# A change to a kernel

A Trainium2 kernel in raw Bass. Each change is traced through the code before it is run; then its result is given, and at the end why.

## The inputs

From the reference program:

~~~python
D_MODEL = 1024
BATCH = 1
SEQ = 256
DEPTH = 4
N_MIXERS = 3
PLE_DIM = 256
D_FF = 2816
EPS = 1e-6
HG_HEADS = 8
HG_DK = D_MODEL // HG_HEADS
HG_DV = D_MODEL // HG_HEADS
HG_CHUNK = 64
ML_HEADS = 4
ML_DQK = D_MODEL // 2 // ML_HEADS
ML_DV = D_MODEL // ML_HEADS
ML_CHUNK = 64
ML_GATE_CAP = 15.0
SW_HEADS = 16
SW_KV_HEADS = 4
SW_GROUP = SW_HEADS // SW_KV_HEADS
SW_HD = 64
WINDOW = 128
SW_BLOCK = 128
N_A = (DEPTH + 2) // 3
N_B = (DEPTH + 1) // 3
N_C = DEPTH // 3
DEPTH_2 = 1
HEAD_DIM = 64
BRANCH_WIDTH = D_MODEL // 2
A_GROUPS = ((128, 1), (512, 4), (2048, 16))
A_HEADS = BRANCH_WIDTH // HEAD_DIM
B_HEADS = BRANCH_WIDTH // HEAD_DIM
B_KV_HEADS = B_HEADS // 4
M_HEADS = 4
M_HEAD_DIM = BRANCH_WIDTH // M_HEADS
N_MEM = 256
GRID_W = 64
ROPE_THETA = 10000.0
Q_BLOCK = 128
NORM_EPS = 1e-6
NEG_INF = -1e30
N_BRANCHES = 3
A_QKV = 3 * len(A_GROUPS) * A_HEADS * HEAD_DIM
B_Q = B_HEADS * HEAD_DIM
B_KV = B_KV_HEADS * HEAD_DIM
M_Q = M_HEADS * M_HEAD_DIM
def setup_inputs(seed=0):
    out = dict(first_inputs(seed))
    for name, value in second_inputs(seed + 1).items():
        if name != "x":
            out[name + "_2"] = value
    return out
def setup_inputs(seed=0):
    import zlib
    import numpy as np
    out = dict(_drawn_inputs(seed))
    spreads = {}
    factors = {'hg_g_norm': 3.362,
     'ml_norm': 6.156,
     'sw_q_norm': 8.0,
     'sw_k_norm': 8.0,
     'sw_sinks': 117.573,
     'b_merge_2': 3.172,
     'q_norm_2': 3.883,
     'k_norm_2': 14.668,
     'g_mem_2': 9.524,
     'w_br_a_2': 3.67,
     'g_post_2': 5.481}
    for name, (base, spread) in spreads.items():
        noise = np.random.default_rng([zlib.crc32(name.encode()), seed]).standard_normal(out[name].shape)
        drawn = base * np.exp(spread * noise) if base else spread * noise
        out[name] = __import__('jax').numpy.asarray(drawn.astype(out[name].dtype))
    for name, factor in factors.items():
        out[name] = (out[name] * factor).astype(out[name].dtype)
    return out
~~~

## The kernel

This version passes the check below. Parts that the changes do not touch are left out, as marked.

~~~python
from contextlib import ExitStack
import numpy as np
import concourse.bass as bass
from concourse import mybir
F32 = mybir.dt.float32
F32R = mybir.dt.float32r
U8 = mybir.dt.uint8
ALU = mybir.AluOpType
ACT = mybir.ActivationFunctionType
AX_X = mybir.AxisListType.X
P = 128
T = 256
# ... lines 13 to 29 left out
HD = 64
# ... lines 31 to 36 left out
UNIT = 2048
RAW = 4
SPLIT = 3
BANKS = 4
# ... lines 41 to 56 left out
    for kind, _ in phases:
# ... lines 58 to 79 left out
    for kind, layer in phases:
# ... lines 81 to 157 left out
S_MLN = S_HGN + 2
S_BIF = S_MLN + KC
# ... lines 160 to 189 left out
MASKED = 4
# ... lines 191 to 196 left out
def constants():
    p = np.arange(P)
    ident = np.eye(P, dtype=np.float32)
# ... lines 200 to 212 left out
    level = np.zeros((P, MASKED, HD), np.float32)
# ... lines 214 to 219 left out
    masked = window < 0
# ... lines 221 to 267 left out
def build(nc, phases, x_t, p_t, mem_t, weights, smalls_d, post_rows, c_common, c_levels, c_swa, c_second, out):
    begin = starts(phases)
    NU = begin[-1]["units"]
    with ExitStack() as ctx:
# ... lines 272 to 294 left out
        S = sb("scratch", [P, 18176])
        ps = ctx.enter_context(nc.psum_tensor("ps", [P, 8, 512], F32))
        eps = sb("eps", [P, 1])
        EPSB = eps[:, 0:1]
        ident, ones, halves, causal, rot, rot32 = (common[:, i * P:(i + 1) * P] for i in range(6))
# ... lines 300 to 303 left out
        def chunks(at, n, t=T):
# ... lines 305 to 312 left out
        weights_used = sem("weights_used")
# ... lines 314 to 349 left out
        def at(i, what):
            return begin[i].get(what, 0)
# ... lines 352 to 356 left out
        def bank(e, ring=BANKS):
            return ps[:, e % ring, :]
        def pair_of(e, ring=BANKS):
# ... lines 360 to 385 left out
        def next_gain(i):
            kind, layer = phases[i]
            if kind == "second":
                return S_GPRE
            place = {"hg": 1, "ml": 1, "sw": 1, "ple": 3}.get(kind)
            if place is None:
                place = 2 if i > 0 and phases[i - 1][0] in ("hg", "ml", "sw") else 0
# ... lines 393 to 395 left out
        FFN_T = [chunks(UNIT + T + 2 * T * i, 2) for i in range(2)]
# ... lines 397 to 400 left out
        HG_F, HG_Q, HG_K = (chunks(i * UNIT, KC) for i in range(3))
        HG_V = S[:, 3 * UNIT:4 * UNIT].rearrange("p (b f) -> p b f", b=TB)
        HG_PQ, HG_SUFFIX = S[:, 4 * UNIT:5 * UNIT], S[:, 2 * UNIT:3 * UNIT]
        HG_TOTAL = [S[:, 0:UNIT]] + [S[:, 6 * UNIT - 2 * UNIT // w:6 * UNIT - UNIT // w] for w in LEVELS[1:]]
        HG_AT = S[:, 6 * UNIT:7 * UNIT].rearrange("p (g t) -> p g t", t=P)
        HG_OFF = S[:, 7 * UNIT:7 * UNIT + 1024].rearrange("p (h t) -> p h t", t=P)
        HG_SQ, HG_RS, HG_GATE = chunks(5 * UNIT, KC), chunks(4 * UNIT, KC), chunks(0, KC)
        LEVELS_IN = S[:, 13056:13056 + MASKED * HD]
# ... lines 409 to 412 left out
        ML_H = chunks(3 * UNIT, KC)
        ML_W = S[:, 4 * UNIT:4 * UNIT + ML_HEADS * 384].rearrange("p (h t) -> p h t", t=384)
        ML_GUARD = chunks(5 * UNIT, 4)
# ... lines 416 to 436 left out
        SE_SQ = chunks(4 * UNIT, 6)
        SE_X = [chunks(12544 + i * 512, 2) for i in range(2)]
        SE_Z = chunks(13568, 2)
        SE_P, SE_PT = S[:, 14080:15104], S[:, 15104:16128]
        SE_GATE = SE_X
        SE_GATES = chunks(7936, KC)
# ... lines 443 to 460 left out
        def head_half(h):
            return slice((h % 2) * HD, (h % 2 + 1) * HD)
        def quad_groups(Q, K, V, pairs, window):
            out = []
            for quad in range(pairs):
                for n in range(TB):
                    k0 = P if window and n == 0 else 0
                    g = dict(slots=4, width=256, k0=k0, scale=HD ** -0.5, scores=[], values=[], quad=quad, n=n)
                    for hh in range(4):
# ... lines 470 to 472 left out
                        keys = slice(0, T - k0)
                        g["scores"].append((slot * 256 + k0, T - k0, Q[r, c, n * P:(n + 1) * P], K[r, quad // 2, keys]))
                        vs = [(V[:, (b * P - k0) // P, kv * HD:(kv + 1) * HD], 2 * slot + b) for b in range(k0 // P, 2)]
# ... lines 476 to 478 left out
        def memory_groups():
            out = []
            for n in range(TB):
                g = dict(slots=4, width=256, k0=0, scale=P ** -0.5, scores=[], values=[], n=n)
                for h in range(M_HEADS):
                    g["scores"].append((h * 256, 256, SE_QM[:, h, n * P:(n + 1) * P], SE_KM[:, h, :]))
                    vs = [(SE_VM[:, b, h * P:(h + 1) * P], 2 * h + b) for b in range(2)]
                    g["values"].append((slice(0, P), h * P, vs))
                out.append(g)
            return out
        def dilated_groups(half):
            out = []
            QA, KA, VA = SE_A[half]
            for hp in range(2):
                for n in range(TB):
                    g = dict(slots=2, width=512, k0=0, scale=HD ** -0.5, scores=[], values=[], masked=True, hp=hp, n=n)
                    own_block = slice(n * P, (n + 1) * P)
                    for a, col, keys in ((0, 0, slice(0, T)), (1, 256, own_block), (2, 384, own_block)):
# ... lines 497 to 499 left out
                    for h in range(2):
                        d = (2 * hp + h) * HD
                        vs = [(VA[:, b, a * 256 + d:a * 256 + d + HD], 4 * h + block_)
                              for a, b, block_ in ((0, 0, 0), (0, 1, 1), (1, n, 2), (2, n, 3))]
                        g["values"].append((head_half(h), 0, vs))
                    out.append(g)
            return out
        def level_bank(l):
            return 2 + (4 + 2 * l) % 6
        def upper(v, w):
            return v.rearrange("p (n a w) -> p n a w", a=2, w=w)[:, :, 1, :]
        def lower(v, w):
            return v.rearrange("p (n a w) -> p n a w", a=2, w=w)[:, :, 0, :]
        def new_sems(tag, names):
            return {n: sem(f"{tag}_{n}") for n in names.split()}
# ... lines 515 to 521 stand in the diff
                     }.get(kind, "")
            own.append(new_sems(f"{kind}{i}", names) if names else {})
        att = new_sems("att", ATT)
        def att_before(i, stage=0):
            g = 2 * SW_KV * sum(k == "sw" for k, _ in phases[:i])
            return g + sum((2, 4, 4, 4)[:stage])
        def memory_and_b():
            out = memory_groups() + quad_groups(SE_QB, SE_KB, SE_VB, 2, False)
            return out
        block = ctx.enter_context(nc.Block())
        @block.sync
        def _(sp):
# ... lines 534 to 549 left out
            for part in range(4):
                sp.wait_ge(out_ready, part + 1)
                b, cols = part % TB, slice(512 * (part // TB), 512 * (part // TB + 1))
# ... lines 553 to 555 left out
        def _(pool):
            def swap_halves(i):
                e0 = at(i, "banks")
                for r in range(12):
                    u = 9 + 9 * (r // 6) + r % 6
                    pool.wait_ge(bank_read, e0 + u + 5)
                    pool.wait_ge(own[i]["roped"], 3 + r)
                    v = SE_X[r % 6 % 2]
                    for a, b in ((0, 32), (32, 0), (64, 96), (96, 64)):
                        pool.dma_start(SE_Z[a:a + 32], v[b:b + 32]).then_inc(own[i]["swapped"], 16)
            pool.wait_ge(x_rest, 16)
            pool.dma_start(common[:], c_common).then_inc(consts_loaded, 16)
            pool.wait_ge(consts_loaded, 16)
            pool.wait_ge(x_updated, KC)
            pool.dma_start(LEVELS_IN, c_levels).then_inc(consts_loaded, 16)
            pool.dma_start(SE_CONST, c_second).then_inc(second_consts, 16)
            for i, (kind, layer) in enumerate(phases):
# ... lines 573 to 578 stand in the diff
                elif kind == "second":
                    pool.wait_ge(p_loaded, 16 * at(i, "ple"))
                    pool.wait_ge(x_updated, KC * max(i - 1, 1))
                    pool.dma_start(SE_MEM, mem_t).then_inc(p_loaded, 16)
                    swap_halves(i)
                    pool.wait_ge(own[i]["merged"], 1)
                    pool.dma_start(SE_POST, post_rows).then_inc(own[i]["post"], 16)
        @block.tensor
        def _(pe):
            def passes(w, a, k, wc, ac, w_first):
                for wp, ap in ((w_hi, a[0]), (w_lo, a[0]), (w_hi, a[1])):
# ... lines 590 to 592 left out
            def project(n, e, a, operand_ready=None, by=1, ring=BANKS, besides={}, order=range(KC)):
                pe.wait_ge(weights_split, n + 1)
                pe.wait_ge(bank_read, e + 1 + BANKS - ring)
                for place, k in enumerate(order):
                    if place in besides:
                        besides[place]()
                    if operand_ready:
                        pe.wait_ge(operand_ready[0], operand_ready[1] + place // by + 1)
                    for half in range(2):
                        wc = slice(k * 256 + half * P, k * 256 + (half + 1) * P)
                        for j, (l, r) in enumerate(passes(n % SPLIT, a, k, wc, slice(0, T), True)):
                            last = nc.tensor.matmul(bank(e, ring)[:, half * T:(half + 1) * T], l, r,
                                                    start=(place == 0 and j == 0 and half == 0),
                                                    stop=(place == KC - 1 and j == 2), skip_group_check=True)
                last.then_inc(weights_used, 1)
            def project_tokens(n, e, a, ring=BANKS, besides={}, operand_ready=None, second_bank=None, first_block=None):
                pe.wait_ge(weights_split, n + 1)
                pe.wait_ge(bank_read, e + 1 + BANKS - ring)
                for b in range(TB):
                    for k in range(KC):
                        if k % 2 == 0 and 4 * b + k // 2 in besides:
                            besides[4 * b + k // 2]()
                        if operand_ready and b == 0:
                            pe.wait_ge(operand_ready, k // 2 + 1)
                        wc = slice(k * 256, (k + 1) * 256)
                        for j, (l, r) in enumerate(passes(n % SPLIT, a, k, wc, slice(b * P, (b + 1) * P), False)):
                            o = bank(e, ring) if b == 0 or second_bank is None else ps[:, second_bank, :]
                            last = nc.tensor.matmul(o[:, b * T:(b + 1) * T], l, r,
                                                    start=(k == 0 and j == 0), stop=(k == KC - 1 and j == 2))
                    if b == 0 and first_block is not None:
                        last.then_inc(first_block, 1)
                last.then_inc(weights_used, 1)
            def rows(n, a, slot, first, last_unit, cleared=None, finished=None):
                pe.wait_ge(weights_split, n + 1)
                for c in range(KC):
                    if cleared and c % 2 == 0:
                        pe.wait_ge(cleared[0], cleared[1] + cleared[2] * (c // 2))
                    for k in range(2):
                        wc = slice(k * D_MODEL + c * P, k * D_MODEL + (c + 1) * P)
                        for j, (l, r) in enumerate(passes(n % SPLIT, a, slot + k, wc, slice(0, T), True)):
# ... lines 633 to 637 left out
                last.then_inc(weights_used, 1)
            def norm_sums(i):
# ... lines 640 to 644 left out
                if phases[i + 1:i + 2] == [("second", 0)]:
                    pe.wait_ge(own[i + 1]["memsum"], 1)
                    nc.tensor.matmul(norm_bank(i)[:, T:2 * T], ones, SE_MSUM, start=True,
                                     stop=True).then_inc(own[i + 1]["memsums"], 1)
# ... lines 649 to 659 left out
            def ffn(i):
                n0, e0, h0 = at(i, "units"), at(i, "banks"), at(i, "hidden")
                x0 = KC * i
                def up(j, operand_ready=None, parts=False):
# ... lines 664 to 666 left out
                    for k in range(KC):
# ... lines 668 to 671 left out
                        for half in range(2):
                            wc = slice(k * 256 + half * P, k * 256 + (half + 1) * P)
                            o = ps[:, up_bank(i, j) + half, :]
                            nc.tensor.matmul(o, w_hi[:, w, wc], both(XG[2][:, k]), start=(k == 0), stop=False,
                                             skip_group_check=True)
                            last = nc.tensor.matmul(o[:, T:2 * T], w_lo[:, w, wc], XG[0][:, k, :], start=False,
                                                    stop=(k == KC - 1), skip_group_check=True)
                    last.then_inc(weights_used, 1)
                def up_in_rows(j):
# ... lines 681 to 683 left out
                    for k in range(KC):
                        for half in range(2):
                            wc = slice(k * 256 + half * P, k * 256 + (half + 1) * P)
                            nc.tensor.matmul(ps[:, up_bank(i, j) + half, :], w_hi[:, w, wc], both(XG[2][:, k]),
                                             start=(k == 0), stop=False, skip_group_check=True)
                    pe.wait_ge(weights_split, n0 + j + 1)
                    for k in range(KC):
                        for half in range(2):
                            wc = slice(k * 256 + half * P, k * 256 + (half + 1) * P)
                            last = nc.tensor.matmul(ps[:, up_bank(i, j) + half, T:2 * T], w_lo[:, w, wc], XG[0][:, k, :],
                                                    start=False, stop=(k == KC - 1), skip_group_check=True)
                    last.then_inc(weights_used, 1)
# ... lines 696 to 708 left out
                def first_down():
# ... lines 710 to 712 left out
                    for c in sorted(range(KC), key=last_up):
                        pe.wait_ge(bank_read, e0 + last_up(c) + 5)
                        for k in range(2):
                            wc = slice(k * D_MODEL + c * P, k * D_MODEL + (c + 1) * P)
                            last = into(c, n % SPLIT, wc, k, start=(k == 0), folded=False)
                    last.then_inc(weights_used, 1)
                def down(d):
# ... lines 720 to 726 left out
                    for c in range(c0 // P, c0 // P + 4):
                        for k in range(4):
                            wc = slice(k * 512 + c % 4 * P, k * 512 + (c % 4 + 1) * P)
# ... lines 730 to 732 left out
                    last.then_inc(weights_used, 1)
# ... lines 734 to 745 left out
            def ple(i):
                n0, e0, x0 = at(i, "units"), at(i, "banks"), KC * i
# ... lines 748 to 750 left out
                project(n0 + 1, e0, XG, (xg_ready, x0), besides={6: lambda: norm_sums(i)}, order=arrival(i))
                project(n0 + 2, e0 + 1, XG)
                project(n0 + 3, e0 + 2, XG)
                pe.wait_ge(rstd_ready, i + 1)
                if phases[i + 1:i + 2] == [("second", 0)]:
                    pe.wait_ge(own[i + 1]["memrs"], 1)
                    project(n0 + 4, e0 + 3, XG)
# ... lines 758 to 761 left out
                for half in range(2):
                    if half:
                        pe.wait_ge(bank_read, e0 + 2 + 5)
                    for k in range(KC):
                        wc = slice(k * 256 + half * P, k * 256 + (half + 1) * P)
                        for j, (l, r) in enumerate(passes(n % SPLIT, XG, k, wc, slice(0, T), True)):
# ... lines 768 to 770 left out
                    last.then_inc(weights_used if half else ple_half, 1)
            def mixer_head(i):
                n0, e0 = at(i, "units"), at(i, "banks")
                project(n0, e0, XG, (xg_ready, KC * i), order=arrival(i))
                project(n0 + 1, e0 + 1, XG)
                norm_sums(i)
                project(n0 + 2, e0 + 2, XG)
                token_columns(i)
                project(n0 + 3, e0 + 3, XG)
            def w_out(i, n, e):
                for u in range(4):
                    project(n + u, e + u, MO, (mo_ready, 4 * rcols(i)) if u == 0 else None, by=2)
            def w_out_by_halves(i, n, e):
                ready = 4 * rcols(i)
                for part in range(2):
                    for u in range(2):
# ... lines 787 to 789 left out
                        for k in range(4 * part, 4 * part + 4):
                            if u == 0:
                                pe.wait_ge(mo_ready, ready + k // 2 + 1)
                            for half in range(2):
                                wc = slice(k * 256 + half * P, k * 256 + (half + 1) * P)
                                for j, (l, r) in enumerate(passes((n + u) % SPLIT, MO, k, wc, slice(0, T), True)):
# ... lines 796 to 798 left out
                        if part == 1:
                            last.then_inc(weights_used, 1)
                for u in range(2, 4):
                    project(n + u, e + u, MO)
            def hg(i):
                m = own[i]
                n0, e0 = at(i, "units"), at(i, "banks")
                mixer_head(i)
                for u in range(4, 8):
                    project(n0 + u, e0 + u, XG)
                def diagonal():
                    pe.wait_ge(bank_read, e0 + 8 + 4)
# ... lines 811 to 820 stand in the diff
                    if l in (1, 2):
                        pe.wait_ge(m["masked"], 1)
                    elif 3 <= l <= 6:
                        pe.wait_ge(m["masked"], l - 1)
                    for half in range(2):
                        pe.wait_ge(m["qk"], 2 * l + half + 1)
                        for g in range(8):
                            at_ = (8 * half + g) * P
                            queries = P if w == HD else HD
                            for t in range(P // queries):
                                own_half = slice(at_ + t * HD, at_ + t * HD + queries)
                                c = g * HD + t * queries // 2
                                o = ps[t * HD:(t + 1) * HD, level_bank(l) + half, c:c + queries // 2]
                                last = nc.tensor.matmul(o.rearrange("p (n w) -> p n w", w=w),
                                                        HG_SUFFIX[:, own_half.start:own_half.start + HD],
                                                        upper(HG_PQ[:, own_half], w), start=True, stop=True)
                        last.then_inc(m["level"], 1)
                def across():
                    l = len(LEVELS)
                    pe.wait_ge(m["copied"], 1)
                    for half in range(2):
                        pe.wait_ge(m["qk"], 2 * l + half + 1)
                        for h in range(4 * half, 4 * half + 4):
                            last = nc.tensor.matmul(ps[:, level_bank(l) + half, (h % 4) * P:(h % 4 + 1) * P],
                                                    HG_SUFFIX[:, h * T:h * T + P], HG_PQ[:, h * T + P:(h + 1) * T],
                                                    start=True, stop=True)
                        last.then_inc(m["level"], 1)
                def outputs():
                    pe.wait_ge(bank_read, e0 + 12 + 4)
                    pe.wait_ge(m["masked"], 1 + MASKED)
                    pe.wait_ge(m["copied"], len(LEVELS) - MASKED + 1)
                    for h in range(HG_HEADS):
                        o = ps[:, 4 + h // 2, (h % 2) * T:(h % 2 + 1) * T]
                        v = HG_V[:, :, h * P:(h + 1) * P]
                        nc.tensor.matmul(o[:, 0:P], v[:, 0, :], HG_AT[:, 2 * h, :], start=True, stop=True)
                        nc.tensor.matmul(o[:, P:T], v[:, 0, :], HG_OFF[:, h, :], start=True, stop=False)
                        last = nc.tensor.matmul(o[:, P:T], v[:, 1, :], HG_AT[:, 2 * h + 1, :], start=False, stop=True)
                        if h % 2:
                            last.then_inc(m["o"], 1)
                def square_sums(p):
                    if p >= 2:
                        pe.wait_ge(m["logs"], p - 1)
                    pe.wait_ge(m["sq"], p + 1)
                    for c in range(2):
                        last = nc.tensor.matmul(ps[:, 2 + p % 2, c * T:(c + 1) * T], ones, HG_SQ[:, 2 * p + c, :],
                                                start=True, stop=True)
                    last.then_inc(m["sums"], 1)
                def both_sums(p):
                    square_sums(p)
                    square_sums(p + 1)
                project_tokens(n0 + 8, e0 + 8, XG, ring=2)
                diagonal()
# ... lines 873 to 882 stand in the diff
                project(n0 + 15, e0 + 15, XG, ring=2)
                pe.wait_ge(m["logs"], 4)
                w_out_by_halves(i, n0 + 16, e0 + 16)
            def ml(i):
                m = own[i]
                n0, e0 = at(i, "units"), at(i, "banks")
                mixer_head(i)
                pe.wait_ge(m["wif"], 1)
                for k in range(KC):
                    last = nc.tensor.matmul(ps[0:GATES, 4, 0:T], tiny[:, 4 * k:4 * k + GATES], x[:, k, :],
                                            start=(k == 0), stop=(k == KC - 1))
                last.then_inc(m["gates"], 1)
                for u in range(4, 8):
                    project_tokens(n0 + u, e0 + u, XG)
                pe.wait_ge(m["row"], 1)
                for b in range(TB):
                    last = nc.tensor.matmul(ps[:, 4, 4 * b:4 * b + 4], ML_ROWS[0:4, 4, b * P:(b + 1) * P],
                                            ident[0:4, 0:4], start=True, stop=True)
# ... lines 901 to 931 left out
                for h in range(ML_HEADS):
                    pe.wait_ge(m["sq"], h + 1)
# ... lines 934 to 936 left out
                    if h % 2:
                        last.then_inc(m["sums"], 1)
                pe.wait_ge(m["h"], ML_HEADS)
                for u in range(8, 12):
                    project(n0 + u, e0 + u, XG)
                w_out(i, n0 + 12, e0 + 12)
            def group_steps(g0, groups):
# ... lines 944 to 952 left out
                def turn(g):
# ... lines 954 to 957 left out
                    for j in range(8):
                        last = nc.tensor.transpose(ps[:, 5 + j // 4, (j % 4) * P:(j % 4 + 1) * P],
                                                   SE_P[:, j * P:(j + 1) * P], ident)
# ... lines 961 to 975 left out
            def attention(g0, groups, bufs):
# ... lines 977 to 996 left out
                def turn(g):
# ... lines 998 to 1001 left out
                    for j in range(G["slots"] * G["width"] // P):
                        if (j * P) % 256 >= G["k0"]:
                            last = nc.tensor.transpose(ps[:, 4 + j // 4, (j % 4) * P:(j % 4 + 1) * P],
                                                       PR[g % len(PR)][:, j * P:(j + 1) * P], ident)
# ... lines 1006 to 1017 left out
            def sw(i):
                m = own[i]
                n0, e0 = at(i, "units"), at(i, "banks")
                def sums(p):
                    pe.wait_ge(m["sq"], p + 1)
                    nc.tensor.matmul(ps[:, 4 + p % 4, :], halves,
                                     SW_SQ[:, 2 * (p % 4):2 * (p % 4) + 2].rearrange("p c t -> p (c t)"),
                                     start=True, stop=True).then_inc(m["sums"], 1)
                mixer_head(i)
                for p in range(4):
                    sums(p)
# ... lines 1029 to 1033 left out
                def first_scores():
                    pe.wait_ge(m["rs"], 4)
# ... lines 1036 to 1047 left out
                def w_out_part(u, chunks_):
# ... lines 1049 to 1061 left out
                    if chunks_[-1] == KC - 1:
                        last.then_inc(weights_used, 1)
# ... lines 1064 to 1076 left out
            def second(i):
# ... lines 1078 to 1095 left out
                def b_sums():
                    for p in range(3):
                        pe.wait_ge(m["sq"], p + 1)
                        n = SE_B[p].shape[1]
                        nc.tensor.matmul(ps[:, 5 + p, 0:n * T], halves, flat(SE_SQ[:, 2 * p:2 * p + n]),
                                         start=True, stop=True).then_inc(m["sums"], 1)
# ... lines 1102 to 1171 left out
            for i, (kind, _) in enumerate(phases):
                XG, MO = operands(i)
                {"ffn": ffn, "ple": ple, "hg": hg, "ml": ml, "sw": sw, "second": second}[kind](i)
        @block.scalar
        def _(act):
            def high(m):
# ... lines 1178 to 1180 left out
                if m >= SPLIT:
                    act.wait_ge(weights_used, m + 1 - SPLIT)
                nc.scalar.copy(w_hi[:, m % SPLIT, :], raw[:, m % RAW, :]).then_inc(weights_hi, 1)
            def norm(i, early, besides=None):
                if phases[i][0] == "second":
                    act.wait_ge(own[i]["xfinal"], 1)
# ... lines 1187 to 1195 left out
                sums = norm_bank(i)[:, 0:T]
                nc.scalar.activation(rstd[:], sums, ACT.Ln, bias=EPSB, scale=1.0 / D_MODEL).then_inc(act_chain, 1)
# ... lines 1198 to 1203 left out
            def link(ins):
                chain[0] += 1
                ins.then_inc(act_chain, 1)
                act.wait_ge(act_chain, chain[0])
            def ffn(i):
                n0, e0, h0 = at(i, "units"), at(i, "banks"), at(i, "hidden")
                def small(j):
                    act.wait_ge(weights_used, n0 + j + 1)
# ... lines 1212 to 1217 left out
                for j in range(HCH):
# ... lines 1219 to 1222 left out
                    gate = FFN_T[j % 2][:, 0]
                    act.wait_ge(up_scaled, h0 + j + 1)
                    nc.scalar.activation(gate, gate, ACT.Silu).then_inc(silu_ready, 1)
# ... lines 1226 to 1229 left out
                for d in range(STEPS):
# ... lines 1231 to 1234 left out
                    if d == 3 and phases[i + 2:i + 3] == [("second", 0)]:
                        act.wait_ge(p_loaded, 16 * (at(i, "ple") + 2))
                        nc.scalar.activation(SE_MSQ, SE_MEM, ACT.Square).then_inc(own[i + 2]["memsq"], 1)
            def ple(i):
                n0, e0 = at(i, "units"), at(i, "banks")
                def memory_log():
                    act.wait_ge(own[i + 1]["memsums"], 1)
# ... lines 1242 to 1245 left out
                if to_second:
                    nc.scalar.activation(SE_RMEM, SE_RMEM, ACT.Exp, scale=-0.5).then_inc(own[i + 1]["memrs"], 1)
# ... lines 1248 to 1275 left out
            def gates_out(i, m, unit, e, value, func):
                for u in range(4):
# ... lines 1278 to 1281 left out
                    nc.scalar.activation(pair, pair, func).then_inc(m["gate"], 1)
                    act.wait_ge(m["prod"], u + 1)
# ... lines 1284 to 1288 left out
            def hg(i):
                m = own[i]
                n0, e0 = at(i, "units"), at(i, "banks")
                if phases[i][1] > 0:
                    act.wait_ge(m["lbdiff"], 1)
                    nc.scalar.activation(tiny[:, 16:48], tiny[:, 16:48], ACT.Exp).then_inc(m["lbexp"], 1)
                norm(i, n0 + SPLIT)
                for u in range(4):
# ... lines 1297 to 1299 left out
                    nc.scalar.activation(k, k, ACT.Sigmoid, scale=-1.0).then_inc(m["sig"], 1)
                    if u:
                        high(n0 + u + SPLIT)
                for u in range(4, 8):
# ... lines 1304 to 1306 left out
                    nc.scalar.activation(q, q, ACT.Silu).then_inc(m["qsilu"], 1)
                for u in range(8, 12):
                    high(n0 + u + SPLIT)
                def copy_rectangles(l):
                    w = LEVELS[l]
                    act.wait_ge(m["masked"], 1 + MASKED)
                    act.wait_ge(m["level"], 2 * l + 2)
                    A = ps[:, level_bank(l):level_bank(l) + 2, :].rearrange("p b (g t) -> p (b g) t", t=HD)
                    for n in range(P // (2 * w)):
                        s = slice(2 * w * n, 2 * w * n + w)
                        ins = nc.scalar.copy(HG_AT[s, :, s.stop:s.stop + w], A[s, :, n * w:(n + 1) * w])
                    ins.then_inc(m["copied"], 1)
                def gate(u):
                    act.wait_ge(bank_read, e0 + 12 + u + 5)
                    pair = HG_GATE[:, 2 * u:2 * u + 2]
                    nc.scalar.activation(pair, pair, ACT.Silu).then_inc(m["gate"], 1)
                def logs():
                    for p in range(4):
                        act.wait_ge(m["sums"], p + 1)
                        ins = nc.scalar.activation(HG_RS[:, 2 * p:2 * p + 2].rearrange("p c t -> p (c t)"),
                                                   ps[:, 2 + p % 2, :], ACT.Ln, bias=EPSB, scale=1.0 / P)
                        ins.then_inc(m["logs"], 1)
                def root(p):
                    act.wait_ge(m["logs"], p + 1)
                    r = HG_RS[:, 2 * p:2 * p + 2]
                    nc.scalar.activation(r, r, ACT.Exp, scale=-0.5).then_inc(m["rs"], 1)
                def operand(u):
                    act.wait_ge(m["prod"], u + 1)
# ... lines 1335 to 1341 left out
                act.wait_ge(m["level"], 2 * l + 2)
                nc.scalar.copy(HG_OFF[:, :, :].rearrange("p h t -> p (h t)"),
                               ps[:, level_bank(l):level_bank(l) + 2, :].rearrange("p b t -> p (b t)")).then_inc(m["copied"], 1)
                gate(1)
                high(n0 + 13 + SPLIT)
                for p in range(4):
                    act.wait_ge(m["o"], p + 1)
                    nc.scalar.activation(HG_SQ[:, 2 * p:2 * p + 2].rearrange("p c t -> p (c t)"), ps[:, 4 + p, :],
                                         ACT.Square).then_inc(m["sq"], 1)
# ... lines 1351 to 1365 left out
            def ml(i):
# ... lines 1367 to 1383 left out
                for h in range(ML_HEADS):
                    act.wait_ge(m["h"], h + 1)
                    nc.scalar.activation(ML_T[:, 2 * h:2 * h + 2], ML_H[:, 2 * h:2 * h + 2],
                                         ACT.Square).then_inc(m["sq"], 1)
# ... lines 1388 to 1392 left out
                for p in range(2):
                    r = ML_GUARD[:, 2 * p:2 * p + 2]
                    nc.scalar.activation(r, r, ACT.Exp, scale=-0.5).then_inc(m["rs"], 1)
# ... lines 1396 to 1448 left out
            def sw(i):
# ... lines 1450 to 1452 left out
                def square(p):
                    act.wait_ge(bank_read, e0 + p + 5)
                    if p >= 4:
                        act.wait_ge(m["qk"], p - 3)
                    nc.scalar.activation(SW_SQ[:, 2 * (p % 4):2 * (p % 4) + 2], sw_pair(p), ACT.Square).then_inc(m["sq"], 1)
                def roots(p0, p1):
                    for p in range(p0, p1):
                        act.wait_ge(m["sums"], p + 1)
                        ins = nc.scalar.activation(
# ... lines 1462 to 1464 left out
                    for p in range(p0, p1):
                        r = SW_SQ[:, 2 * (p % 4):2 * (p % 4) + 2]
                        nc.scalar.activation(r, r, ACT.Exp, scale=-0.5).then_inc(m["rs"], 1)
# ... lines 1468 to 1495 left out
            def second(i):
# ... lines 1497 to 1501 left out
                for p in range(3):
                    act.wait_ge(bank_read, e0 + 4 + p + 5)
                    n = SE_B[p].shape[1]
                    nc.scalar.activation(SE_SQ[:, 2 * p:2 * p + n], SE_B[p], ACT.Square).then_inc(m["sq"], 1)
                    high(n0 + 4 + p + SPLIT)
                for p in range(3):
                    act.wait_ge(m["sums"], p + 1)
                    n = SE_B[p].shape[1]
                    ins = nc.scalar.activation(SE_SQ[:, 2 * p:2 * p + n].rearrange("p c t -> p (c t)"),
                                               ps[:, 5 + p, 0:n * T], ACT.Ln, bias=EPSB, scale=1.0 / HD)
                link(ins)
                for p in range(3):
                    r = SE_SQ[:, 2 * p:2 * p + SE_B[p].shape[1]]
                    nc.scalar.activation(r, r, ACT.Exp, scale=-0.5).then_inc(m["rs"], 1)
# ... lines 1516 to 1528 left out
                def fill(br):
                    if br == 2:
                        act.wait_ge(weights_used, n0 + 39)
# ... lines 1532 to 1534 left out
                for u in range(6):
# ... lines 1536 to 1538 left out
                    nc.scalar.activation(t, t, ACT.Silu).then_inc(m["gate"], 1)
# ... lines 1540 to 1545 left out
                for br in range(3):
                    for u in range(4):
                        high(n + u + SPLIT)
                        act.wait_ge(bank_read, e + u + 5)
                        for c in (2 * u, 2 * u + 1):
                            b = S_BM + 8 * BRANCHES[br] + c
                            ins = nc.scalar.activation(SE_GATES[:, c], SE_GATES[:, c], ACT.Sigmoid, bias=smalls[:, b:b + 1])
                        ins.then_inc(m["merge"], 1)
# ... lines 1554 to 1566 left out
                for u in range(3):
                    act.wait_ge(weights_used, n + u + 1)
# ... lines 1569 to 1573 left out
                act.wait_ge(weights_used, n + 4)
# ... lines 1575 to 1590 left out
        def _(dve):
            chain = [0]
            def link(ins):
                chain[0] += 1
                ins.then_inc(dve_chain, 1)
# ... lines 1596 to 1646 left out
            def scale(n, e, dst, ring=BANKS):
                dve.wait_ge(weights_used, n + 1)
                V.tensor_tensor(dst, pair(e % ring, True), row(rstd[:], 2), ALU.mult).then_inc(bank_read, 1)
            def scale_tokens(n, e, dst, col, ring=BANKS):
                dve.wait_ge(weights_used, n + 1)
                for b in range(TB):
                    ins = V.tensor_scalar(dst[:, b], pair(e % ring, True)[:, b], rcol[:, col + b:col + b + 1], None,
                                          ALU.mult)
                ins.then_inc(bank_read, 1)
# ... lines 1656 to 1658 left out
            def ffn(i):
# ... lines 1660 to 1687 left out
                def between(d):
# ... lines 1689 to 1694 left out
                    if d == 4 and phases[i + 2:i + 3] == [("second", 0)]:
                        dve.wait_ge(own[i + 2]["memsq"], 1)
                        sum_chunks(SE_MSQ, SE_MSUM).then_inc(own[i + 2]["memsum"], 1)
# ... lines 1698 to 1700 left out
                def fold_small(u):
                    dve.wait_ge(weights_used, n0 + HCH + STEPS - 3 + (u == 0))
# ... lines 1703 to 1709 left out
                for place, u in enumerate(LATE):
                    if u == 0:
                        dve.wait_ge(acc_ready, at(i, "acc") + 1)
                    else:
                        dve.wait_ge(weights_used, n0 + HCH + STEPS - (u != 1))
# ... lines 1715 to 1721 left out
            def ple(i):
# ... lines 1723 to 1743 left out
                if to_second:
# ... lines 1745 to 1752 left out
                    gated(3).then_inc(own[i + 1]["xfinal"], 1)
                    dve.wait_ge(own[i + 1]["xfinal"], 1)
# ... lines 1755 to 1768 left out
                dve.wait_ge(weights_used, n0 + 5)
# ... lines 1770 to 1774 left out
            def memory_operand(i, c0, n):
                ready = own[i + 1]
                if c0 == 0:
                    dve.wait_ge(p_loaded, 16 * (at(i, "ple") + 2))
                    dve.wait_ge(weights_used, at(i, "units") + 1)
# ... lines 1780 to 1785 left out
            def tail(i, m, unit, e, gate, value):
# ... lines 1787 to 1790 left out
                for u in range(4):
                    g, v, o = gate[:, 2 * u:2 * u + 2], value[:, 2 * u:2 * u + 2], OUT[:, 2 * u:2 * u + 2]
# ... lines 1793 to 1797 left out
                    dve.wait_ge(m["gate"], u + 1)
                    V.tensor_tensor(o, v, g, ALU.mult).then_inc(m["prod"], 1)
# ... lines 1800 to 1802 left out
            def residual(i, unit, e, banks_on=0):
                for u in range(4):
                    dve.wait_ge(weights_used, unit + u + 1)
# ... lines 1806 to 1810 left out
            def lower_bounds(i, layer):
                m = own[i]
# ... lines 1813 to 1820 left out
                V.tensor_tensor(e.rearrange("p (l c) -> p l c", c=KC), lb.rearrange("p (l c) -> p l c", c=KC),
                                tiny[:, 48:56].unsqueeze(1).broadcast_to([P, DEPTH, KC]),
                                ALU.subtract).then_inc(m["lbdiff"], 1)
                dve.wait_ge(m["lbexp"], 1)
# ... lines 1825 to 1836 left out
            def hg(i):
                m = own[i]
                n0, e0 = at(i, "units"), at(i, "banks")
                lower_bounds(i, phases[i][1])
                norm(i, n0 + SPLIT)
                for u in range(4):
                    if u == 2:
                        columns(i)
                    two = slice(2 * u, 2 * u + 2)
                    scale(n0 + u, e0 + u, HG_K[:, two])
                    dve.wait_ge(m["sig"], u + 1)
                    for c in (2 * u, 2 * u + 1):
                        V.tensor_scalar(HG_K[:, c], HG_K[:, c], tiny[:, c:c + 1], None, ALU.mult)
                    for c in (2 * u, 2 * u + 1):
                        ins = V.tensor_scalar(HG_F[:, c], HG_F[:, c], tiny[:, c:c + 1], tiny[:, 8 + c:9 + c], ALU.mult,
                                              ALU.add)
                    ins.then_inc(m["forget"], 1)
# ... lines 1854 to 1858 left out
                def queries(p):
                    dve.wait_ge(m["qsilu"], p + 1)
                    ins = V.tensor_tensor(HG_PQ[:, 512 * p:512 * (p + 1)], HG_Q[:, 2 * p:2 * p + 2].rearrange("p c t -> p (c t)"),
                                          HG_F[:, 2 * p:2 * p + 2].rearrange("p c t -> p (c t)"), ALU.mult)
                    if p % 2:
                        ins.then_inc(m["qk"], 1)
                def grow(l):
                    w = LEVELS[l]
                    for half in range(2):
                        part = slice(1024 * half, 1024 * (half + 1))
                        t = HG_TOTAL[l][:, 1024 // w * half:1024 // w * (half + 1)].rearrange("p (n a) -> p n a", a=2)
                        q, k = upper(HG_PQ[:, part], w), lower(HG_SUFFIX[:, part], w)
                        n = q.shape[1]
                        dve.wait_ge(m["level"], 2 * l + half + 1)
                        V.tensor_tensor(q, q, t[:, :, 0:1].broadcast_to([P, n, w]), ALU.mult)
# ... lines 1874 to 1881 stand in the diff
                    dve.wait_ge(m["masked"], l + 1)
                    A = ps[:, level_bank(l):level_bank(l) + 2, :].rearrange("p b (g n w) -> p (b g) n w", n=HD // w, w=w)
                    mask = levels[:, l * HD:(l + 1) * HD].rearrange("p (n w) -> p n w", w=w)
                    to = HG_AT.rearrange("p g (n a w) -> p g n a w", a=2, w=w)[:, :, :, 1, :]
                    V.copy_predicated(to, mask.unsqueeze(1).broadcast_to([P, 16, HD // w, w]), A).then_inc(m["masked"], 1)
                def normalise(p):
                    two = slice(2 * p, 2 * p + 2)
                    dve.wait_ge(m["rs"], p + 1)
                    g = S_HGN + phases[i][1] // 3
                    return V.scalar_tensor_tensor(OUT[:, two], pair(4 + p, True), smalls[:, g:g + 1], HG_RS[:, two],
                                                  ALU.mult, ALU.mult)
                def multiply_gate(p):
                    two = slice(2 * p, 2 * p + 2)
                    dve.wait_ge(m["gate"], p + 1)
                    V.tensor_tensor(OUT[:, two], OUT[:, two], HG_GATE[:, two], ALU.mult).then_inc(m["prod"], 1)
# ... lines 1897 to 1900 left out
                def tokens(u):
                    scale_tokens(n0 + u, e0 + u, HG_V[:, :, 256 * (u - 8):256 * (u - 7)], 0, ring=2)
                def gate(u):
                    scale(n0 + 12 + u, e0 + 12 + u, HG_GATE[:, 2 * u:2 * u + 2], ring=2)
                for u in range(4, 8):
                    scale(n0 + u, e0 + u, HG_Q[:, 2 * (u - 4):2 * (u - 4) + 2])
                    low(n0 + u + SPLIT)
                    if u == 4:
                        dve.wait_ge(m["forget"], 4)
                        totals(0)
                    elif u == 5:
                        totals(1)
                        totals(2)
                    elif u == 6:
# ... lines 1915 to 1939 left out
                gate(0)
                low(n0 + 12 + SPLIT)
                grow(6)
                gate(1)
                low(n0 + 13 + SPLIT)
                gate(2)
# ... lines 1946 to 1952 left out
                gate(3)
# ... lines 1954 to 1961 left out
            def ml(i):
                m = own[i]
                n0, e0 = at(i, "units"), at(i, "banks")
                g = next_gain(i)
                V.tensor_tensor(tiny[:, 0:64].rearrange("p (j k g) -> p j k g", j=2, g=4),
                                smalls[:, S_WIF:S_WIF + 64].rearrange("p (k j g) -> p j k g", j=2, g=4),
                                smalls[:, g:g + KC].unsqueeze(1).unsqueeze(3).broadcast_to([P, 2, KC, 4]),
                                ALU.mult).then_inc(m["wif"], 1)
                norm(i, n0 + SPLIT)
                R = [ML_ROWS[0:4, j] for j in range(8)]
                one_row = ones[0:4, 0:1].broadcast_to([4, T])
                for u in range(8):
# ... lines 1974 to 1982 left out
                    if u == 3:
                        dve.wait_ge(m["gates"], 1)
                        for j in range(2):
                            rows_j = slice(32 * j, 32 * j + 4)
                            link(V.tensor_tensor(R[j], ps[rows_j, 4, 0:T], rstd[rows_j, :], ALU.mult))
                            ins = V.tensor_scalar(R[j], R[j], smalls[0:4, S_BIF + j:S_BIF + j + 1], None, ALU.add)
                        ins.then_inc(m["lin"], 1)
# ... lines 1990 to 2018 left out
                for p in range(2):
                    two = slice(2 * p, 2 * p + 2)
                    dve.wait_ge(m["sums"], p + 1)
# ... lines 2022 to 2024 left out
                for c in range(KC):
                    dve.wait_ge(m["rs"], c // 4 + 1)
                    ins = V.scalar_tensor_tensor(ML_H[:, c], ML_H[:, c], gain(S_MLN, c), ML_GUARD[:, c // 2], ALU.mult,
# ... lines 2028 to 2030 left out
            def group_steps(g0, groups, place):
                def stats(g):
                    return tiny[:, 32 * (g % 3):32 * (g % 3) + 32]
                def logits(g):
# ... lines 2035 to 2040 left out
                    if "masked" in G:
                        dve.wait_ge(att["turned"], g0 + g)
                        masked = SE_P.rearrange("p (s k) -> p s k", s=n)
# ... lines 2044 to 2048 left out
                def probs(g):
# ... lines 2050 to 2055 left out
                    for s in range(n):
                        p = SE_P[:, s * w:(s + 1) * w]
                        ins = V.tensor_scalar(p, p, t[:, 16 + s:17 + s], None, ALU.mult)
                    ins.then_inc(att["probs"], 1)
# ... lines 2060 to 2066 left out
            def attention(g0, groups, bufs, out):
# ... lines 2068 to 2086 left out
                def probs(g):
# ... lines 2088 to 2093 left out
                    for s in range(n):
                        p = PR[g % len(PR)][:, s * w + k0:(s + 1) * w]
                        ins = V.tensor_scalar(p, p, t[:, 16 + s:17 + s], None, ALU.mult)
                    ins.then_inc(att["probs"], 1)
# ... lines 2098 to 2102 left out
            def normalise(dst, g, roots, count):
                for c in range(dst.shape[1]):
                    ins = V.scalar_tensor_tensor(dst[:, c], dst[:, c], g, roots[:, c], ALU.mult, ALU.mult)
                ins.then_inc(count, 1)
            def sw(i):
# ... lines 2108 to 2116 left out
                def roots(p):
                    dve.wait_ge(m["rs"], p + 1)
# ... lines 2119 to 2155 left out
            def second(i):
# ... lines 2157 to 2164 left out
                for u in range(2):
                    dve.wait_ge(weights_used, n0 + u + 1)
# ... lines 2167 to 2183 left out
                for p in range(3):
                    dve.wait_ge(m["rs"], p + 1)
# ... lines 2186 to 2253 left out
                for u in range(6):
# ... lines 2255 to 2260 left out
                    dve.wait_ge(m["gate"], u + 1)
# ... lines 2262 to 2271 left out
                for br in range(3):
# ... lines 2273 to 2281 left out
                    for u in range(4):
                        t, two = SE_GATES[:, 2 * u:2 * u + 2], SE_MERGED[:, 2 * u:2 * u + 2]
                        dve.wait_ge(m["merge"], 4 * br + u + 1)
                        dve.wait_ge(*((m["rows"], 3 * br + u + 1) if u < 3 else (weights_used, n + 6)))
# ... lines 2286 to 2357 left out
~~~

## The check

Each version is built for the chip and then run in the instruction-level simulator with its race detector on. The run must end, and the outputs must be finite and agree with the reference within bounds. A version can fail by a data race, a semaphore race, a deadlock, NaN or inf, wrong values, a read of memory that it has not written, or a refusal by the build. The simulator fills memory that was never written with NaN and refuses most reads of bytes that still belong to an earlier tile.

## Change 1, to the kernel above

~~~diff
--- before.py
+++ after.py
@@ -515,7 +515,7 @@
         ATT = "scores bias exp probs turned pt out taken"
         own = []
         for i, (kind, _) in enumerate(phases):
-            names = {"hg": "lbdiff lbexp sig forget qsilu qk diag level masked copied o sq sums logs rs gate prod",
+            names = {"hg": "lbdiff lbexp sig forget qsilu qk blank diag level masked copied o sq sums logs rs gate prod",
                      "ml": "wif gates lin soft row cols ucol bcast arg exp scores w num den guard gexp nrm h sq sums rs done gate prod",
                      "sw": "sq sums rs qk",
                      "second": "xfinal memhi memready memsq memsum memsums memrs memcols sq sums rs x rot swapped roped gate gated mhi mlo merge merged high low post fsq fin frs block turned vturn rows"
@@ -573,6 +573,9 @@
                 if kind == "ple":
                     pool.wait_ge(x_updated, KC * i)
                     pool.dma_start(PLE_P, p_t[layer]).then_inc(p_loaded, 16)
+                elif kind == "hg":
+                    pool.wait_ge(weights_used, at(i, "units") + 1)
+                    nc.gpsimd.memset(HG_AT[HD:P, :, 0:HD], 0.0).then_inc(own[i]["blank"], 1)
                 elif kind == "sw":
                     pool.wait_ge(x_updated, KC * (i + 1))
                     pool.dma_start(distances[:], c_swa).then_inc(phase_consts, 16)
@@ -811,10 +814,11 @@
                     pe.wait_ge(m["forget"], 4)
                     pe.wait_ge(m["qsilu"], 4)
                     for g in range(16):
-                        h, b = g // 2, g % 2
-                        last = nc.tensor.matmul(ps[:, 2 + g // 4, (g % 4) * P:(g % 4 + 1) * P],
-                                                HG_K[:, h, b * P:(b + 1) * P], HG_Q[:, h, b * P:(b + 1) * P],
-                                                start=True, stop=True)
+                        for t in range(2):
+                            own_half = slice((g % 2) * P + t * HD, (g % 2) * P + (t + 1) * HD)
+                            o = ps[t * HD:(t + 1) * HD, 2 + g // 8, (g % 8) * HD:(g % 8 + 1) * HD]
+                            last = nc.tensor.matmul(o, HG_K[:, g // 2, own_half], HG_Q[:, g // 2, own_half],
+                                                    start=True, stop=True)
                     last.then_inc(m["diag"], 1)
                 def level(l):
                     w = LEVELS[l]
@@ -873,10 +877,10 @@
                 level(0)
                 project_tokens(n0 + 9, e0 + 9, XG, ring=2)
                 level(1)
-                project_tokens(n0 + 10, e0 + 10, XG, ring=2, besides={4: lambda: level(2)})
+                project_tokens(n0 + 10, e0 + 10, XG, ring=2, besides={5: lambda: level(2)})
                 project_tokens(n0 + 11, e0 + 11, XG, ring=2, besides={2: lambda: level(3)})
                 level(4)
-                project(n0 + 12, e0 + 12, XG, ring=2, besides={4: lambda: level(5)})
+                project(n0 + 12, e0 + 12, XG, ring=2, besides={5: lambda: level(5)})
                 project(n0 + 13, e0 + 13, XG, ring=2, besides={2: lambda: level(6), 6: across})
                 project(n0 + 14, e0 + 14, XG, ring=2,
                         besides={2: outputs, 3: lambda: both_sums(0), 6: lambda: both_sums(2)})
@@ -1874,8 +1878,13 @@
                         V.tensor_tensor(k, k, t[:, :, 1:2].broadcast_to([P, n, w]), ALU.mult).then_inc(m["qk"], 1)
                 def take_diagonal():
                     dve.wait_ge(m["diag"], 1)
-                    A = ps[:, 2:6, :].rearrange("p b (g t) -> p (b g) t", t=P)
-                    V.tensor_tensor(HG_AT, A, ident.unsqueeze(1).broadcast_to([P, 16, P]), ALU.mult).then_inc(m["masked"], 1)
+                    dve.wait_ge(m["blank"], 1)
+                    for t in range(2):
+                        r = slice(t * HD, (t + 1) * HD)
+                        A = ps[r, 2:4, :].rearrange("p b (g t) -> p (b g) t", t=HD)
+                        ins = V.tensor_tensor(HG_AT[r, :, r], A, ident[r, r].unsqueeze(1).broadcast_to([HD, 16, HD]),
+                                              ALU.mult)
+                    ins.then_inc(m["masked"], 1)
                 def take(l):
                     w = LEVELS[l]
                     dve.wait_ge(m["level"], 2 * l + 2)
~~~

### Trace

1. The hunks in order.
- Sems: `blank` joins the hg name list, one per hg phase.
- Pool: an hg branch waits `weights_used` and memsets `HG_AT[HD:P, :, 0:HD]`.
- PE `diagonal`: 16 products of 128 by 128 in banks 2 to 5 become 32 of 64 by 64 in banks 2 and 3.
- PE `besides`: `level(2)` and `level(5)` move from key 4 to key 5.
- DVE `take_diagonal`: a `blank` wait, then two half-partition multiplies into `HG_AT`.

2. Semaphores. `own.append(new_sems(...))` creates `blank` for each hg phase. Two hg phases add two semaphores. The visible lists hold 19 (hg, new), 23, 4 and some 37 names, plus 9 in ATT, so two hg phases, one ml, one sw and one second reach about 111 before the single ones. The Trainium skill gives 256 on the core, of which some are reserved, and nothing suggests exhaustion. `blank` has one increment, on the memset, and one wait, for 1.

3. Diagonal indices. For g=0, t=0: `own_half` is 0:64, output partitions 0:64, bank 2, columns 0:64. For g=7, t=1: h=3, `own_half` is 192:256, partitions 64:128, bank 2, columns 448:512. For g=8 the bank becomes 3 at column 0. For g=15, t=1: h=7, 192:256, bank 3, columns 448:512. `HG_K` has 256 tokens per chunk, so all slices fit. The contraction still spans 128 partitions, and the output is 64 by 64 fp32 starting at partition 0 or 64, both legal column tiles. Each product is a lone group with `start=True`. Its bit clearing covers its own quadrants and nothing accumulates there, so earlier columns keep their data.

4. Does the DVE read match? `ps[r, 2:4, :]` as `p (b g) t` with t=64 gives 2·8=16 groups; group 9 is bank 3, columns 64:128, which is where g=9 was written. The output `HG_AT[r, :, r]` is 64 by 16 by 64. `ident[r, r]` is the diagonal block, an identity of 64, broadcast over 16. For t=1 all three operands start at partition 64. One input is in PSUM and one in SBUF, so the limit of one PSUM tensor input holds and no pair of SBUF tensors in different quadrants arises. The increment sits on the second of two in-order DVE instructions, so `masked` reaches 1 once, as before.

5. Which parts of `HG_AT` are now written, and by whom? Block (0:64, 0:64) and block (64:128, 64:128) come from `take_diagonal`. Block (64:128, 0:64) comes from the memset. Block (0:64, 64:128) is written by neither. With seven levels, each doubling (`level(0)` to `level(6)`, and `across` at `len(LEVELS)`), the last width is 64: `queries = P if w == HD else HD`. `copy_rectangles` at w=64 runs n=0, s=0:64, and copies `A[0:64, :, 0:64]` into `HG_AT[0:64, :, 64:128]`, the whole missing block. `level(6)` wrote those 64 columns for every group: c = 64g, width 64. `outputs` waits `m["copied"]` for 7-4+1 = 4, three rectangle levels and the `HG_OFF` copy, before reading. So the matmuls see all four blocks written.

6. Do the masked levels read that missing block? `copy_predicated` in `take(l)` addresses all 16 groups and both column halves, but replaces only where the mask is set. An unset element keeps its old bytes. Those in the missing block are replaced by the w=64 copy. On the source side, `take(2)` now reads bank 4 and 5 columns that the old diagonal had filled, such as partitions 0:64 of the t=1 columns. The mask excludes them. Banks 6 and 7 have the same holes under `take(0)`, outside the old diagonal's banks. Whether earlier phases wrote every byte rests on unseen `up_bank` and norm lines; a value that is not selected does not reach the output.

7. PSUM ordering. `diagonal` waits `bank_read` for e0+12, the read of unit e0+7, which frees banks 2 and 3. `level_bank` gives 6, 2, 4, 6, 2, 4, 6 and 2 for across. `level(1)` into bank 2 waits `masked` 1, set after both DVE reads. `level(2)` into bank 4 still waits 1, more than it needs. `level(4)` waits 3, after `take(1)` read bank 2; `level(5)` waits 4, after `take(2)` read bank 4. These thresholds still fit, since `masked` counts the same.

8. The moved keys. In `project_tokens` the key is `4*b + k//2`, so key 5 fires at b=1, k=2; keys reach 7, so `level(2)` runs exactly once. In `project` key 5 fires at place 5 of 0 to 7. Neither call has `operand_ready`, so between the old and new spot there are only matmuls into bank 0 or 1, disjoint from the level's banks. Both spots precede the unit's `weights_used`, so any consumer of the unit waits for the same events as before. No new cycle arises.

9. Pool progress. For hg the pool waits `weights_used` at n0+1, incremented by the first hg projection. That projection needs weights and `xg_ready`, not the pool's memset. Pool then increments `blank`, and DVE proceeds to `take_diagonal` later. The initial pool waits end with `x_updated` at KC, and the later ple branch waits only phase progress. No loop closes. The memset targets SBUF, which GpSimd may write, and a 64-partition slice at partition 64 is ordinary.

10. Is the memset ordered against older users of those bytes? `HG_AT` spans S columns 12288:14336. Inside hg, `HG_TOTAL` ends by 12288, `HG_SQ` by 12288 and `HG_OFF` starts at 14336, so none overlap. PE finishing unit n0 implies `xg_ready`, hence the previous phase's residual and what fed it.

11. One resident does overlap: `LEVELS_IN` is S[13056:13312], that is groups 6 and 7 of `HG_AT`. The pool issues its DMA once `x_updated` reaches KC and does not wait for it; later in the same queue comes the memset, and issue does not order completion. The memset is safe if the conversion into `levels` precedes hg's operand, since then DMA, `consts_loaded`, conversion, `xg_ready` and `weights_used` form a chain. If it stands later in the hg body, the memset races it. The converting lines are left out. The old code needed the conversion only before `take_diagonal`, so this is open. It cannot be asserted as a fault from the printed lines.

12. Order after the memset. DVE waits `blank`; `masked` follows; ACT and PE wait `masked`. So `outputs` reads the zeros after they land, and no other writer touches block (64:128, 0:64), since predicated writes there have unset masks for causal order and follow `blank` on DVE.

13. Weighing. Shapes, banks, block coverage and counts close on printed lines. The riskiest new access is the Pool memset over the bytes of `LEVELS_IN`; `pool.wait_ge(weights_used, at(i, "units") + 1)` covers it if the conversion precedes the hg operand. The forecast is a pass, with a data race there as the main alternative.

Verdict before the run: it passes the check (chance of passing: 64 in 100).

### Result

The version passed the check. It also gave the right result on a Trainium2 chip.

## Why change 1 passed

A near version failed with a data race:

~~~text
RaceCondition: Single-core race (core 0)
WRITE(scratch) without proper synchronization with prior op WRITE(scratch) which is Pool instruction #8, but this WRITE is only synchronized with Pool instructions through #4.
Prior Instruction I-125 :  PL Memset wait:S[weights_used]>=34 out=[dt.float32@scratch_set+1175552:[[18176, 64], [128, 16], [1, 64]]] mode=Const constant=0  update:S[hg1_blank]++1
Current Instruction I-21927 : DVE CopyPredicated wait:S[hg1_masked]>=1 out=[dt.float32@scratch_set+12289:[[18176, 128], [2, 1024]]] in=[dt.uint8@levels_set:[[256, 128], [0, 16], [1, 64]], dt.float32@ps_set+3072:[[4096, 128], [1, 1024]]]  update:S[hg1_masked]++1
~~~

From that version to this one:

~~~diff
--- before.py
+++ after.py
@@ -854,5 +854,4 @@
                     pe.wait_ge(m["masked"], 1 + MASKED)
                     pe.wait_ge(m["copied"], len(LEVELS) - MASKED + 1)
-                    pe.wait_ge(m["blank"], 1)
                     for h in range(HG_HEADS):
                         o = ps[:, 4 + h // 2, (h % 2) * T:(h % 2 + 1) * T]
@@ -1880,4 +1879,5 @@
                 def take_diagonal():
                     dve.wait_ge(m["diag"], 1)
+                    dve.wait_ge(m["blank"], 1)
                     for t in range(2):
                         r = slice(t * HD, (t + 1) * HD)
~~~

The weak spot is the added memset. `nc.gpsimd.memset(HG_AT[HD:P, :, 0:HD], 0.0)` runs on Pool, and DVE writes the same buffer later. What keeps the two in order is `dve.wait_ge(m["blank"], 1)` in `take_diagonal`, ahead of every `copy_predicated` on the DVE queue.

The near version put that wait on PE, before `outputs` read `HG_AT`. The reader was therefore ordered after the memset, but the DVE writer was not. The message names the pair: Pool Memset I-125, updating `hg1_blank`, and DVE CopyPredicated I-21927, which waits only `hg1_masked`>=1. I-21927 writes from column 12289 in steps of 2, 1024 elements on 128 partitions. Those are the odd columns of all 16 groups, so `take(0)` at width 1. The memset starts at 64·18176 + 12288 = 1175552, so on partitions 64 to 127 the odd columns among 0 to 63 of each group are shared.

The rule comes from the message: a predicated copy counts as a write over its whole output pattern, whatever its mask holds, and two engines' writes to the same bytes need an order. With the wait on DVE the later chain also holds: `ins.then_inc(m["masked"], 1)` follows `blank`, and `outputs` waits `m["masked"]` for `1 + MASKED`, so PE needs no wait of its own.

The trace in hindsight. The forecast was right. Step 12 decided it: the predicated writes "follow `blank` on DVE".

Step 2 is false: "19 (hg, new), 23, 4 and some 37 names, plus 9 in ATT" should be 18, 24, 4, 31 and 8, so 103 rather than "about 111".

Step 12 is false in "no other writer touches block (64:128, 0:64)": the message counts CopyPredicated there as a write.

Step 13 named the `LEVELS_IN` overlap as riskiest; the near version's fault was the DVE pair instead. Steps 11 and 13 left that overlap open on left-out lines; the pass shows the detector found no race there. Steps 5 and 6 also leaned on the unprinted `LEVELS` and mask contents.

To carry over. When part of a buffer's initialisation moves to another engine, check that the first later writer of those bytes waits for it, not only the final reader, and count a predicated copy as writing its whole output pattern.
